# A change to a kernel

A Trainium2 kernel in Tile for eight cores. Each change is traced through the code before it is run; then its result is given, and at the end why.

## The inputs

From the reference program:

~~~python
D_MODEL = 1024
BATCH = 1
SEQ = 512
DEPTH = 2
N_META = 16
ATT_BLOCK = 128
ATT_HEADS = 16
ATT_HEAD_DIM = 64
DN_HEADS = 8
DN_HEAD_DIM = 128
DN_CONV = 4
DN_CHUNK = 64
FFN_DIM = 2816
FFN_CONV = 3
N_ATTN_LAYERS = (DEPTH + 1) // 2
N_DN_LAYERS = DEPTH // 2
ATT_HD = ATT_HEADS * ATT_HEAD_DIM
DN_HD = DN_HEADS * DN_HEAD_DIM
ATT_IN = 4 * ATT_HD + ATT_HEADS
DN_IN = 4 * DN_HD + 2 * DN_HEADS
EPS = 1e-6
NEG = -1e30
kernel_name = "fox_gdn_hybrid_trunk"
_drawn_inputs = setup_float32
def setup_float32(seed: int = 0) -> dict:
    key = jax.random.key(0)
    ks = jax.random.split(key, 24)
    D = D_MODEL
    nrm = lambda k, shape, s: jax.random.normal(k, shape, jnp.float32) * s
    gain = lambda k, shape: 1.0 + 0.1 * jax.random.normal(k, shape, jnp.float32)
    dt = jnp.exp(jax.random.uniform(ks[12], (N_DN_LAYERS, DN_HEADS), jnp.float32,
                                    np.log(1e-3), np.log(1e-1)))
    return {
        "x": nrm(ks[0], (BATCH, SEQ, D), 1.0),
        "meta_tokens": nrm(ks[1], (N_META, D), 1.0),
        "norm_mix_pre": gain(ks[2], (DEPTH, D)),
        "norm_mix_post": gain(ks[3], (DEPTH, D)),
        "norm_ffn_pre": gain(ks[4], (DEPTH, D)),
        "norm_ffn_post": gain(ks[5], (DEPTH, D)),
        "attn_w_in": nrm(ks[6], (N_ATTN_LAYERS, D, ATT_IN), D ** -0.5),
        "attn_b_forget": jax.random.uniform(ks[7], (N_ATTN_LAYERS, ATT_HEADS), jnp.float32, 2.0, 6.0),
        "attn_q_norm": gain(ks[8], (N_ATTN_LAYERS, ATT_HEAD_DIM)),
        "attn_k_norm": gain(ks[9], (N_ATTN_LAYERS, ATT_HEAD_DIM)),
        "attn_w_out": nrm(ks[10], (N_ATTN_LAYERS, ATT_HD, D), ATT_HD ** -0.5),
        "dn_w_in": nrm(ks[11], (N_DN_LAYERS, D, DN_IN), D ** -0.5),
        "dn_conv": nrm(ks[13], (N_DN_LAYERS, DN_CONV, 3 * DN_HD), DN_CONV ** -0.5),
        "dn_a_log": jnp.log(jax.random.uniform(ks[14], (N_DN_LAYERS, DN_HEADS), jnp.float32, 1.0, 16.0)),
        "dn_dt_bias": dt + jnp.log(-jnp.expm1(-dt)),
        "dn_o_norm": gain(ks[15], (N_DN_LAYERS, DN_HEAD_DIM)),
        "dn_w_out": nrm(ks[16], (N_DN_LAYERS, DN_HD, D), DN_HD ** -0.5),
        "ffn_w_up": nrm(ks[17], (DEPTH, D, 2 * FFN_DIM), D ** -0.5),
        "ffn_conv": nrm(ks[18], (DEPTH, FFN_CONV, 2 * FFN_DIM), FFN_CONV ** -0.5),
        "ffn_w_down": nrm(ks[19], (DEPTH, FFN_DIM, D), FFN_DIM ** -0.5),
    }
def setup_float32(seed=0):
    import zlib
    import numpy as np
    out = dict(_drawn_inputs(seed))
    spreads = {}
    factors = {}
    for name, (base, spread) in spreads.items():
        noise = np.random.default_rng([zlib.crc32(name.encode()), seed]).standard_normal(out[name].shape)
        drawn = base * np.exp(spread * noise) if base else spread * noise
        out[name] = __import__('jax').numpy.asarray(drawn.astype(out[name].dtype))
    for name, factor in factors.items():
        out[name] = (out[name] * factor).astype(out[name].dtype)
    return out
def setup_inputs():
    return {k: jnp.asarray(v).astype(jnp.bfloat16) for k, v in setup_float32(0).items()}
~~~

## The kernel

This version passes the check below. Parts that the changes do not touch are left out, as marked.

~~~python
import contextlib
from concourse import bass, mybir
F32 = mybir.dt.float32
I32 = mybir.dt.int32
BF = mybir.dt.bfloat16
AF = mybir.ActivationFunctionType
OP = mybir.AluOpType
AX = mybir.AxisListType
G = [list(range(8))]
EPS = 1e-6
NEG = -1e30
RK, RA, RB = 1.59495378e9, -2.25330471, 2.28251846
DBG = None
REC = None
MANUAL = ("PE", "Activation", "DVE")
NWARM = 84
ORDER = """
in x1 vA x1 wm*2 x0 co wm qkA1 dnB1 atA0 vB qkB0 p1 fiA x1 atB0 wm*4 x1 atB1 x0 wm qkA0 pvB wm atA1 qkB1 wm x1 x0 x1
wm*2 x0 in wm in x0 p1 qkA1 re qkA0*3 qkB0 p1 vB qkA0 vA wm qkB1 qkA1 qkB0 qkA1*2 qkB0 qkB1 vB prA1m vA qkA0 qkA1
qkB1 wm*2 qkB0 qkB1 vA atB0 prA0f vA atB1 vB vA co vA*2 atA0 vB*2 vA upB0 atA1 vA*2 qkB0 vB ga atB0 atB1 wm vB
atB0*2 ga atA0 atB0 atB1 wm vB atB1 wm*2 atB1 ga pvA wm atA1 prA0m dnA0 vB prA1f wm vB atA1 ga atB0 ga vB wm*4 qkB1
wm ga*3 atB1 atB0 atB1 ga atB1 atB0*2 atA1*2 x0 atA0 wm atA0 wm atA0 atB1 atA1 atB0 wm atA0 atB0*2 atB1 atB0 atA0 wm
# ... lines 23 to 43 left out
def input_shard_spec():
    return {}
class Sched:
    def __init__(self, nc):
        self.nc = nc
        self.tasks, self.events, self.pe, self.dve, self.now = {}, {}, 0.0, 0.0, 0.0
        self.log, self.cur = [], None
    def spawn(self, name, gen, rank=5, t=None):
        assert name not in self.tasks, name
        self.tasks[name] = [self.now if t is None else t, (rank, len(self.tasks)), gen, None, self.cur]
    def set(self, name, after=0.0):
        self.events[name] = self.now + after
        if REC is not None:
            REC["ev"][name] = self.cur
# ... lines 58 to 114 left out
def pec(n, cols):
    return n * max(cols, 64) / 2300
class Half:
    def __init__(self, s, c0, L, C, blocks, b0):
        self.s, self.c0, self.L, self.C = s, c0, L, C
        self.n = L // 8
        self.blocks = blocks
        self.b0 = b0
        self.nc = -(-L // C)
        self.ct = [min(C, L - i * C) for i in range(self.nc)]
    def __repr__(self):
        return self.s
HA = Half("A", 0, 256, 128, [128, 128], 0)
HB = Half("B", 256, 272, 96, [96, 96, 80], 2)
HS = [HA, HB]
BS = [0, 128, 256, 352, 448, 528]
def kernel(tc, ins, outs):
# ... lines 132 to 134 left out
    V, P = nc.vector, nc.gpsimd
    class A_:
        last = []
        @staticmethod
        def _run(f, *a, **k):
            i = f(*a, **k)
            A_.last = A_.last[-5:] + [i]
            return i
        @staticmethod
        def activation(*a, **k):
            return A_._run(nc.scalar.activation, *a, **k)
        @staticmethod
        def copy(*a, **k):
            return A_._run(nc.scalar.copy, *a, **k)
        @staticmethod
        def mul(*a, **k):
            return A_._run(nc.scalar.mul, *a, **k)
    def dump(name, ap):
        if DBG is None:
            return
        d = nc.dram_tensor("dbg_" + name, list(ap.shape), ap.dtype)
        nc.sync.dma_start(out=d[:], in_=ap)
        DBG[name] = "dbg_" + name
    paced = []
    SYNC = mybir.DependencyInfo(mybir.DependencyClass.Sync, mybir.DependencyReason.DATA)
    held, hold = [], []
    def sync(out, in_):
        if hold:
            held.append(lambda: nc.sync.dma_start(out=out, in_=in_))
            return None
        return nc.sync.dma_start(out=out, in_=in_)
    def load(out, in_, depth=2):
        if hold:
            held.append(lambda: load(out, in_, depth))
            return None
        d = nc.sync.dma_start(out=out, in_=in_)
        if len(paced) >= depth:
            tc.add_manual_dep(d.ins, paced[-depth].ins.name, SYNC, reason="pace")
        paced.append(d)
        return d
    NOSYNC = mybir.DependencyInfo(mybir.DependencyClass.NoSync, mybir.DependencyReason.DATA)
    epoch = {"load": None, "users": []}
    SETS = {AF.Ln: ("natural_log_exp_and_others",), AF.Tanh: ("exp_and_others", "gelu_apprx_tanh_and_others"),
            AF.Exp: ("natural_log_exp_and_others", "exp_and_others"), AF.Gelu_apprx_tanh: ("gelu_apprx_tanh_and_others",)}
    def table(name):
        if epoch.get("name") == name:
            return
        i = nc.scalar.preload_act_table_set(name)
        for u in epoch["users"] + A_.last + ([epoch["load"]] if epoch["load"] is not None else []):
            tc.add_manual_dep(i.ins, u.ins.name, NOSYNC, reason="table")
        epoch["load"], epoch["users"], epoch["name"] = i, [], name
    def act(out, in_, func, **k):
        if epoch.get("name") not in SETS[func]:
            table(SETS[func][0])
        i = nc.scalar.activation(out, in_, func, **k)
        tc.add_manual_dep(i.ins, epoch["load"].ins.name, NOSYNC, reason="table")
        epoch["users"].append(i)
        return i
# ... lines 193 to 198 left out
    ):
        ep_c = tc.sbuf_pool(name="ep", bufs=1)
        ep = ep_c.__enter__()
        def ps(shape=None, dt=F32):
            return pp.tile(shape or [128, 512], dt, name="ps", tag="ps", bufs=8)
        def mm(o, l, r, s=True, e=True):
            return nc.tensor.matmul(o, l, r, start=s, stop=e)
        def tmp(shape, dt, name, tag=None, bufs=2):
            early = name[:2] in ("xn", "rq", "lf", "ch", "nc", "PT", "os", "mx", "mn") or name in ("sq", "rc")
            return (ep if early else sp).tile(shape, dt, name=name, tag=tag or name, bufs=bufs)
        x = ins["x"][0]
        meta = ins["meta_tokens"]
        xr = ep.tile([64, 1024], BF, name="xr")
        mt = ep.tile([16, 1024], BF, name="mt")
        w0 = wp.tile([128, 8, 516], BF, name="w0")
        win = ins["attn_w_in"][0].rearrange("(k p) c -> p k c", p=128)
        ident = cp.tile([128, 128], BF, name="ident")
        V.memset(ident[:], 1.0)
        P.affine_select(out=ident[:], in_=ident[:], pattern=[[-1, 128]], compare_op=OP.is_equal, fill=0.0, base=0, channel_multiplier=1)
        prm1 = cp.tile([16, 128], BF, name="prm1")
        prmq = cp.tile([2, 128], BF, name="prmq")
        prm2 = cp.tile([49, 128], BF, name="prm2")
        bfr = cp.tile([1, 2], BF, name="bfr")
        bf2 = cp.tile([1, 2], BF, name="bf2")
        fcr = cp.tile([12, 352], BF, name="fcr")
        dcr = cp.tile([4, 3, 128], BF, name="dcr")
# ... lines 225 to 239 left out
        def load_params():
            for j, n in enumerate(["norm_mix_post", "norm_ffn_pre", "norm_ffn_post"]):
                sync(out=prm2[j * 16:j * 16 + 16, :], in_=ins[n].rearrange("l (k p) -> (l k) p", p=128))
            sync(out=prm2[48:49, :], in_=ins["dn_o_norm"][0:1, :])
            sync(out=bf2[:, 0:1], in_=ins["dn_a_log"][0:1, bass.ds(pid, 1)])
            sync(out=bf2[:, 1:2], in_=ins["dn_dt_bias"][0:1, bass.ds(pid, 1)])
            for l in range(2):
                for gu in range(2):
                    r = (l * 2 + gu) * 3
                    sync(out=fcr[r:r + 3, :], in_=ins["ffn_conv"][l][:, bass.ds(pid * 352 + gu * 2816, 352)])
            sync(out=dcr[:], in_=ins["dn_conv"][0].rearrange("t (s c) -> t s c", s=3)[:, :, bass.ds(pid * 128, 128)])
        def load_wo(l, src):
            t = wp.tile([128, 8, 1024], BF, name=f"wo{l}", tag="wo")
            src = src.rearrange("(k p) n -> p k n", p=128)
            for k in range(8):
                load(t[:, k], src[:, k])
            return t
        wo0 = load_wo(0, ins["attn_w_out"][0])
        load_params()
        cat = nc.dram_tensor("cat", [128, 1024], BF)
        sync(out=cat[0:16, :], in_=meta[:, :])
        sync(out=cat[16:128, :].rearrange("(r a) c -> r a c", a=16), in_=x[0:224, :].rearrange("(r b a) c -> r b a c", b=2, a=16)[:, 1])
        xo = [ep.tile([H.n, 1024], BF, name=f"xo{H.s}") for H in HS]
# ... lines 263 to 265 left out
        def load_up(l):
            t = wp.tile([128, 8, 704], BF, name=f"up{l}")
            src = ins["ffn_w_up"][l].rearrange("(k p) c -> p k c", p=128)
            for k in range(0, 8, 2):
                for gu in range(2):
                    load(t[:, k:k + 2, gu * 352:gu * 352 + 352], src[:, k:k + 2, bass.ds(pid * 352 + gu * 2816, 352)])
            return t
        def load_down(l):
            t = wp.tile([128, 3, 1024], BF, name=f"down{l}")
            for m in range(3):
                n = 128 if m < 2 else 96
                load(t[0:n, m], ins["ffn_w_down"][l][bass.ds(pid * 352 + m * 128, n), :])
            return t
        up0 = load_up(0)
        dw0 = load_down(0)
        w1 = wp.tile([128, 8, 512], BF, name="w1")
        win1 = ins["dn_w_in"][0].rearrange("(k p) c -> p k c", p=128)
        wba = wp.tile([128, 8, 2], BF, name="wba")
# ... lines 284 to 290 left out
        blk64 = cp.tile([128, 128], BF, name="blk64")
# ... lines 292 to 294 left out
        warm = cp.tile([128, 512], BF, name="warm")
        V.memset(warm[:], 0.0)
        onesD = cp.tile([128, 128], BF, name="onesD")
        V.memset(onesD[:], 1.0 / 1024)
        onerow = cp.tile([1, 128], BF, name="onerow")
        V.memset(onerow[:], 1.0)
        epsrow = cp.tile([1, 64], BF, name="epsrow")
        V.memset(epsrow[:], EPS)
        epsc = cp.tile([128, 2], F32, name="epsc")
# ... lines 304 to 307 left out
        maskU = cp.tile([128, 128], BF, name="maskU")
        triw = cp.tile([128, 272], BF, name="triw")
        mall = cp.tile([34, 1], F32, name="mall")
# ... lines 311 to 313 left out
        pc = cp.tile([128, 128], F32, name="pc")
        scb = cp.tile([128, 4], F32, name="scb")
        gq8 = cp.tile([128, 1], F32, name="gq8")
        gok = cp.tile([128, 1], F32, name="gok")
        ealog = cp.tile([128, 1], F32, name="ealog")
        fcc = cp.tile([128, 3, 12], F32, name="fcc")
        dcc = cp.tile([128, 12], F32, name="dcc")
        dgs = cp.tile([128, 12, 128], BF, name="dgs")
# ... lines 322 to 338 left out
        def params2():
# ... lines 340 to 345 left out
            V.tensor_copy(scb[:, 2:4], t[:, 0:2])
            act(ealog[:], scb[:, 2:3], AF.Exp)
            t = ps([128, 3, 12], BF)
            for m in range(3):
                M = 128 if m < 2 else 96
                nc.tensor.transpose(t[0:M, m], fcr[:, m * 128:m * 128 + M], ident[0:12, 0:12])
            V.tensor_copy(fcc[:, 0:2], t[:, 0:2])
            V.tensor_copy(fcc[0:96, 2], t[0:96, 2])
            t = ps([128, 3, 4], BF)
            for s in range(3):
                nc.tensor.transpose(t[:, s], dcr[:, s], ident[0:4, 0:4])
            V.tensor_copy(dcc[:], t[:].rearrange("p s t -> p (s t)"))
        def rsqrt(dst, src, shape, nm):
            y = tmp(shape, F32, "rsy" + nm)
            q = tmp(shape, F32, "rsq" + nm)
            V.tensor_scalar(y[:].bitcast(I32), src.bitcast(I32), -0.5, RK, OP.mult, OP.add)
            yield 0, 0.12, 0.1
            V.tensor_tensor(q[:], y[:], y[:], OP.mult)
            yield 0, 0.12, 0.1
            V.tensor_tensor(q[:], q[:], src, OP.mult)
            yield 0, 0.12, 0.1
            h2 = tmp(shape, F32, "rsh" + nm)
            V.scalar_tensor_tensor(h2[:], q[:], RA, q[:], OP.add, OP.mult)
            yield 0, 0.12, 0.1
            V.scalar_tensor_tensor(dst, h2[:], RB, y[:], OP.add, OP.mult)
            yield 0, 0.12, 0.1
        wos, ups, dws = (wo0, wo1), (up0, up1), (dw0, dw1)
        aT = ep.tile([128, 8, 528], BF, name="aT")
        ms = ep.tile([128, 6], F32, name="ms")
        def gains(w):
            return pc[:, 0:8].unsqueeze(2).to_broadcast([128, 8, w])
        def t_x(i):
# ... lines 378 to 381 left out
            sq = ep.tile([n, 1024], BF, name=f"xn{i}")
            A_.activation(sq[:, 0:512], src[:, 0:512], AF.Square, scale=1.0 / 32, accum_out=m2[:, 0:1])
            V.scalar_tensor_tensor(sq[:, 512:], src[:, 512:], 1.0 / 1024, src[:, 512:], OP.mult, OP.mult, accum_out=m2[:, 1:2])
            yield 0, 0
            V.tensor_tensor(m, m2[:, 0:1], m2[:, 1:2], OP.add)
            act(m, m, AF.Ln, bias=eps[0:n])
            act(m, m, AF.Exp, scale=-0.5)
            yield 0, 0
            d = ep.tile([n, n], BF, name=f"dg{i}")
# ... lines 391 to 402 left out
            for H, c, w in ((HA, 0, 30), (HB, 30, 34)):
                a = ep.tile([128, 8, w], BF, name="xt" + H.s)
# ... lines 405 to 409 left out
            for f in held:
                d = f()
                if last is None:
                    tc.add_manual_dep(d.ins, made.ins.name, SYNC, reason="pace")
                else:
                    tc.add_manual_dep(d.ins, last.ins.name, NOSYNC, reason="pace")
# ... lines 416 to 418 left out
            for H, a, w in parts:
                c = 16 if H is HA else H.c0
                pairs.append((a[:], aT[:, :, c:c + 8 * w].rearrange("p k (r t) -> p k r t", t=w)))
            exchange(*pairs, repeat="R p k f -> S p k R f")
# ... lines 423 to 425 left out
        def t_warm():
            for _ in range(NWARM):
                mm(ps()[:], ident[:], warm[:])
                yield 0.26, 2.5
        qa = ep.tile([128, 2, 528], BF, name="qa")
        ka = ep.tile([128, 2, 528], BF, name="ka")
        P.memset(ka[96:128], 1.0)
        va = ep.tile([128, 5, 2, 65], BF, name="va")
        gate = ep.tile([128, 5, 128], BF, name="gate")
        zf = ep.tile([128, 5, 2], F32, name="zf")
        lfx = ep.tile([128, 5, 2, 34], BF, name="lfx")
        car = ep.tile([34, 1], F32, name="car")
        ogs = [ep.tile([128, 128], BF, name=f"og{b}") for b in range(5)]
        sch = Sched(nc)
        ev = sch.set
        def t_init():
            V.memset(qa[64:128], 1.0)
            yield 0, 0
            V.memset(ka[64:96], 0.0)
            yield 0, 0
            V.memset(va[:, :, :, 64:65], 2.0)
            V.memset(zf[:], 0.0)
            V.memset(lfx[:], 0.0)
            ev("init")
            yield 0, 0
        def t_qk(H, s):
            cs = slice(H.c0, H.c0 + H.L)
            yield "meta"
            yield ("x", H)
            p = ps()
            for k in range(8):
                mm(p[:, 0:H.L], w0[:, k, s * 128:(s + 1) * 128], aT[:, k, cs], k == 0, k == 7)
            sq = tmp([128, 272], BF, "sq")
            A_.activation(sq[:, 0:H.L], p[:, 0:H.L], AF.Square)
            yield pec(8, H.L), 0.45
            yield "pq"
            p2 = ps()
            mm(p2[:, 0:H.L], blk64[:], sq[:, 0:H.L])
            r = tmp([128, 272], F32, "rqk")
            act(r[:, 0:H.L], p2[:, 0:H.L], AF.Ln, bias=eps)
            act(r[:, 0:H.L], r[:, 0:H.L], AF.Exp, scale=-0.5)
            gc = gq8[:] if s == 0 else pc[:, 66:67]
            dst = qa if s == 0 else ka
# ... lines 469 to 473 left out
        def t_v(H):
# ... lines 475 to 478 left out
            for j, nb in enumerate(H.blocks):
                b = H.b0 + j
                p = ps()
                for k in range(8):
                    mm(p[0:nb, 0:258], aT[:, k, BS[b]:BS[b] + nb], w0[:, k, 256:514], k == 0, k == 7)
                V.tensor_tensor(zf[0:nb, b], p[0:nb, 256:258], scb[0:nb, 0:2], OP.add)
                V.tensor_copy(va[0:nb, b, :, 0:64], p[0:nb, 0:128].rearrange("p (h d) -> p h d", h=2))
                A_.copy(ogs[b][0:nb], p[0:nb, 128:256])
# ... lines 487 to 489 left out
            nb = len(H.blocks)
            lf = tmp([128, 3, 2], F32, "lf")
            A_.activation(lf[:, 0:nb], zf[:, bs], AF.Abs)
            act(lf[:, 0:nb], lf[:, 0:nb], AF.Exp, scale=-1.0)
            act(lf[:, 0:nb], lf[:, 0:nb], AF.Ln, bias=one)
            ev(("ln", H))
            V.scalar_tensor_tensor(lf[:, 0:nb], zf[:, bs], 0.0, lf[:, 0:nb], OP.min, OP.subtract)
            hi = tmp([128, 3, 2], BF, "lfh")
            V.tensor_copy(hi[:, 0:nb], lf[:, 0:nb])
            for d in range(2):
# ... lines 500 to 502 left out
            yield 0, 2.2
            yield "c0"
            p = ps()
            for j, kb in enumerate(H.blocks):
                for e in range(2):
                    c = BS[H.b0 + j] - H.c0
                    mm(p[0:34, c:H.L], lfx[0:kb, H.b0 + j, e, :], triw[0:kb, 0:H.L - c], j == 0 and e == 0, j == nb - 1 and e == 1)
            c = p[0:34, 0:H.L]
            chi = tmp([34, 272], BF, "chi", bufs=1)
            ncf = tmp([34, 272], F32, "ncf", bufs=1)
            if H is HA:
                A_.activation(chi[:, 0:H.L], c, AF.Copy, scale=-1.0)
                V.tensor_scalar(ncf[:, 0:H.L], c, -1.0, None, OP.mult)
                V.tensor_copy(car[:], p[0:34, H.L - 1:H.L])
            else:
                V.tensor_scalar(ncf[:, 0:H.L], c, car[:], -1.0, OP.add, OP.mult)
                A_.copy(chi[:, 0:H.L], ncf[:, 0:H.L])
            for hh in range(2):
                r = slice(32 * hh, 32 * hh + 2)
                V.scalar_tensor_tensor(ka[64:66, hh, H.c0:H.c0 + H.L], chi[r, 0:H.L], mall[r], ncf[r, 0:H.L], OP.mult, OP.add)
            yield pec(4, 200), 1.6
            ev(("c", H))
        def t_gates():
            yield ("ln", HA)
            yield ("ln", HB)
            table("exp_and_others")
            for b in range(5):
                nb = BS[b + 1] - BS[b]
                act(gate[0:nb, b], ogs[b][0:nb], AF.Tanh, scale=0.5)
                V.tensor_scalar(gate[0:nb, b], gate[0:nb, b], 1.0, None, OP.add)
                yield 0, 0
            yield 0, 0
            ev("exp")
        def t_res():
            yield "exp"
            yield "ld"
            for H, t in zip(HS, xo):
                p = ps([128, 8, 34], BF)
                for k in range(8):
                    nc.tensor.transpose(p[:, k, 0:H.n], t[:, k * 128:(k + 1) * 128], ident[0:H.n, 0:H.n])
                h = ap.tile([128, 8, H.n], F32, name=f"h0{H.s}", tag="h" + H.s, bufs=2)
                V.tensor_copy(h[:], p[:, :, 0:H.n])
                H.h = h
                yield pec(8, 64), 0
            ev("res")
        def t_params():
            yield "exp"
# ... lines 550 to 562 left out
        def t_att(H, hh):
            c0, L, nb = H.c0, H.L, len(H.blocks)
            tg = f"{H.s}{hh}"
            mns = []
            mxps = []
            if H is HB:
# ... lines 569 to 571 left out
                for j, nq in enumerate(H.blocks):
                    b = H.b0 + j
                    mxp = tmp([128, 2], F32, "mxp" + tg, bufs=3)
                    s0 = ps()
                    mm(s0[0:nq, 0:256], qa[0:66, hh, BS[b]:BS[b] + nq], ka[0:66, hh, 0:256])
# ... lines 577 to 582 left out
            yield "exp"
            yield "c0"
            for j, nq in enumerate(H.blocks):
                b = H.b0 + j
                ql = qa[0:66, hh, BS[b]:BS[b] + nq]
                s1 = ps()
                d0 = BS[b] - c0
                if d0:
                    mm(s1[0:nq, 0:d0], ql, ka[0:66, hh, c0:c0 + d0])
                dg = s1[0:nq, d0:d0 + nq]
                mm(dg, ql, ka[0:66, hh, BS[b]:BS[b] + nq], True, False)
                mm(dg, ident[0:nq, 0:nq], maskU[0:nq, 0:nq], False, True)
                mn = tmp([128, 1], BF, "mn" + tg, bufs=3)
                if H is HB:
                    mxp = mxps[j]
# ... lines 598 to 605 left out
            for mn, d0, nq in mns:
                mm(pr[96:97, d0:d0 + nq], mn[0:nq], ident[0:nq, 0:nq])
            A_.copy(qa[96:97, hh, c0:c0 + L], pr[96:97, 0:L])
            yield pec(3, 64) + 0.1, 0.5
            if hh == 0:
                H.pt = ep.tile([128, 2 * (H.b0 + nb), 272], BF, name="pt" + H.s, tag="pt" + H.s)
# ... lines 612 to 615 left out
            for b in range(H.b0 + nb):
                kb = BS[b + 1] - BS[b]
                q0 = max(BS[b], c0)
                N = c0 + L - q0
                s2 = ps()
# ... lines 621 to 628 left out
                pt = H.pt[:, 2 * b + hh]
                act(pt[0:kb, 0:N], s2[0:kb, 0:N], AF.Exp)
                H.PT[hh, b] = (pt, q0)
                yield pec(1, N) + 0.05, 0.1
            yield 0, 0.4
            ev(("pt", H, hh))
        def t_pv(H):
# ... lines 636 to 639 left out
            ob = ap.tile([128, 8, H.n], BF, name="ob" + H.s, tag="ob" + H.s)
            obf = ob[:].rearrange("p r t -> p (r t)")
            osbs = []
            for j, nq in enumerate(H.blocks):
                b = H.b0 + j
                osb = tmp([128, 128], BF, "osb", bufs=3)
                po = ps([128, 2, 65])
                for hh in range(2):
                    for kbi in range(b + 1):
                        kb = BS[kbi + 1] - BS[kbi]
                        pt, q0 = H.PT[hh, kbi]
                        mm(po[0:nq, hh], pt[0:kb, BS[b] - q0:BS[b] - q0 + nq], va[0:kb, kbi, hh, :], kbi == 0, kbi == b)
                rc = tmp([128, 2], F32, "rc", bufs=4)
                V.reciprocal(rc[0:nq], po[0:nq, :, 64])
                for hh in range(2):
# ... lines 655 to 658 left out
            for osb, b, nq in osbs:
                t = ps([128, 128], BF)
                nc.tensor.transpose(t[:, 0:nq], osb[0:nq, :], ident[0:nq, 0:nq])
                A_.copy(obf[:, BS[b] - H.c0:BS[b] - H.c0 + nq], t[:, 0:nq])
                yield 0.05, 0
            yield 0, 0.4
# ... lines 665 to 670 left out
        def exchange(*pairs, **pat):
            turn.append(0)
            with tc.collective(replica_groups=G, shared_outs=[d for _, d in pairs], sems=len(pairs), stream=len(turn) % 2) as cc:
                incs = [cc.remote_dma_broadcast_einops(d, s, remote_sem=r, **pat) for (s, d), r in zip(pairs, cc.sems)]
                for (_, d), r, inc in zip(pairs, cc.sems, incs):
                    cc.wait_inc(r, inc, acquire=[d])
        def send_heads(H, ob, l):
            H.oT = ap.tile([128, 8, H.n], BF, name="oT" + H.s, tag="oT" + H.s)
            exchange((ob[:], H.oT[:]), rearrange="R p S f -> S p R f")
        def gather(H, an):
            g = ap.tile([128, 8, 8, H.n], BF, name="g" + H.s, tag="g" + H.s)
            exchange((an[:], g[:]), repeat="R p k f -> S p k R f")
            H.g = g[:].rearrange("p k r f -> p k (r f)")
        def t_proj(H, l, ffn):
            n = H.n
            gpost, gpre = (48 + 8 * l, 8 if l == 0 else None) if ffn else (16 + 8 * l, 32 + 8 * l)
            def gcol(base):
                return pc[:, base:base + 8].unsqueeze(2).to_broadcast([128, 8, n])
            yield ("part", H, l) if ffn else ("oT", H, l)
            p = ps()
            f = p[:, 0:8 * n].rearrange("p (k t) -> p k t", k=8)
            if ffn:
                for r in range(8):
                    mm(p[:, 0:8 * n], ident[:], H.part[:, r], r == 0, r == 7)
                yield pec(8, 8 * n), 0
            else:
                for m in range(8):
                    for k in range(8):
                        mm(f[:, m], wos[l][:, k, m * 128:(m + 1) * 128], H.oT[:, k, :], k == 0, k == 7)
                    yield pec(8, n), 0
            yield "params"
            yield "res"
            sch.spawn(f"po{H.s}{l}{'mf'[ffn]}", t_post(H, l, ffn, f, gpost, gpre, gcol), 0)
        def t_post(H, l, ffn, f, gpost, gpre, gcol):
            n = H.n
            def stat(src):
                sq = tmp([128, 8, n], BF, "sqn" + H.s)
                A_.activation(sq[:], src, AF.Square)
                return sq
            def stat2(sq):
                p = ps()
                mm(p[:, 0:n], onerow[:], epsrow[:, 0:n], True, False)
                for k in range(8):
                    mm(p[:, 0:n], onesD[:], sq[:, k, :], False, k == 7)
                r = tmp([128, n], F32, "rst" + H.s)
                yield pec(9, n), 0.1
                yield from rsqrt(r[:], p[:, 0:n], [128, n], H.s)
                return r[:].unsqueeze(1).to_broadcast([128, 8, n])
            sq = stat(f)
            fg = tmp([128, 8, n], F32, "fg" + H.s)
            V.tensor_tensor(fg[:], f, gcol(gpost), OP.mult)
            yield 0, 0.5, 0.01
            r = yield from stat2(sq)
            V.tensor_tensor(fg[:], fg[:], r, OP.mult)
            if gpre is None:
                hb = ap.tile([128, 8, n], BF, name="hb" + H.s)
                V.tensor_tensor(hb[:], H.h[:], fg[:], OP.add)
                H.hb = hb
                yield 0, 0.1, 0.7
                ev(("out", H))
                return
            yield 0, 0.1, 0.35
            hn = ap.tile([128, 8, n], F32, name="hn", tag="h" + H.s, bufs=2)
            V.tensor_tensor(hn[:], H.h[:], fg[:], OP.add)
            H.h = hn
            sq = stat(hn[:])
            hg = tmp([128, 8, n], F32, "hg" + H.s)
            V.tensor_tensor(hg[:], hn[:], gcol(gpre), OP.mult)
            yield 0, 0.4, 0.35
            r = yield from stat2(sq)
            an = ap.tile([128, 8, n], BF, name="an", tag="an" + H.s)
            V.tensor_tensor(an[:], hg[:], r, OP.mult)
            yield 0, 0.1, 0.35
            gather(H, an)
            yield 0, 2.9
            ev(("g", H, l, ffn))
        gbs = {}
        for H in HS:
            gbs[H] = ap.tile([128, 3, H.L], BF, name="gb" + H.s)
        ucs = [ap.tile([128, 530], BF, name=f"uc{i}") for i in range(6)]
        for u in ucs:
            V.memset(u[:, 0:2], 0.0)
        PEC = [(m, 0) for m in range(3)] + [(2, 1)]
        fdg = cp.tile([128, 2, 4, 3, 128], BF, name="fdg")
        def make_fdg(l):
            for i, (m, gu) in enumerate(PEC):
                M = 128 if m < 2 else 96
                for tp in range(3):
                    c = (l * 2 + gu) * 3 + tp
                    V.tensor_scalar(fdg[0:M, l, i, tp, 0:M], ident[0:M, 0:M], fcc[0:M, m, c:c + 1], None, OP.mult)
                yield 0, 0
        def t_up(H, l):
            n, L, c0 = H.n, H.L, H.c0
            gb = gbs[H]
            yield ("g", H, l, False)
            yield ("fdg", l)
            if l == 0:
                yield "expdone"
            if H is HB:
                yield ("up", l)
            g, up = H.g, ups[l]
            table("gelu_apprx_tanh_and_others")
            res = {}
            def conv(m, gu):
                M = 128 if m < 2 else 96
                u = ucs[m * 2 + gu]
                p = ps()
                for tp in range(3):
                    mm(p[0:M, 0:L], fdg[0:M, l, PEC.index((m, gu)), tp, 0:M], u[0:M, tp + c0:tp + c0 + L], tp == 0, tp == 2)
                if gu == 0:
                    gl = tmp([128, 272], F32, "gl" + H.s)
                    act(gl[0:M, 0:L], p[0:M, 0:L], AF.Gelu_apprx_tanh)
                    res[m, 0] = gl[0:M, 0:L]
                else:
                    res[m, 1] = p[0:M, 0:L]
            def prod(m):
                M = 128 if m < 2 else 96
                V.tensor_tensor(gb[0:M, m, :], res[m, 0], res[m, 1], OP.mult)
            for m in range(3):
                M = 128 if m < 2 else 96
                for gu in range(2):
                    p = ps()
                    c = gu * 352 + m * 128
                    for k in range(8):
                        mm(p[0:M, 0:L], up[:, k, c:c + M], g[:, k, :], k == 0, k == 7)
                    u = ucs[m * 2 + gu]
                    A_.copy(u[0:M, 2 + c0:2 + c0 + L], p[0:M, 0:L])
                    yield pec(8, L), 0
                    if (m, gu) in PEC:
                        if gu == 1:
                            conv(m, 0)
                            yield pec(3, L), 0.15
                            conv(m, gu)
                            yield pec(3, L), 0
                    else:
                        cw = fcc[0:M, m, (l * 2 + gu) * 3:(l * 2 + gu) * 3 + 3]
                        y = tmp([128, 272], F32, "y" + H.s)
                        A_.mul(y[0:M, 0:L], p[0:M, 0:L], cw[:, 2:3])
                        for tp in (1, 0):
                            V.scalar_tensor_tensor(y[0:M, 0:L], u[0:M, tp + c0:tp + c0 + L], cw[:, tp:tp + 1], y[0:M, 0:L], OP.mult, OP.add)
                        res[m, 1] = y[0:M, 0:L]
                    if gu == 1:
                        if m < 2:
                            conv(m, 0)
                            yield pec(3, L), 0, 1.15
                        prod(m)
            ev(("up", l))
            if H is HB:
                ev(("upB", l))
                if l == 0:
                    table("natural_log_exp_and_others")
            yield 0, 0.5, 0.35
            ev(("gb", H, l))
        def t_down(H, l):
            n, L = H.n, H.L
            gb = gbs[H]
            yield ("gb", H, l)
            part = ap.tile([128, 8, 8, n], BF, name="ps" + H.s, tag="ps" + H.s)
            for m in range(8):
                p = ps()
                for kt in range(3):
                    K = 128 if kt < 2 else 96
                    mm(p[:, 0:L], dws[l][0:K, kt, m * 128:(m + 1) * 128], gb[0:K, kt, :], kt == 0, kt == 2)
                (A_.copy if m % 2 else V.tensor_copy)(part[:, :, m, :], p[:, 0:L].rearrange("p (r t) -> p r t", t=n))
                yield pec(3, L), 0
            yield 0, 0.4
            recv = ap.tile([128, 8, 8 * n], BF, name="pr" + H.s, tag="pr" + H.s)
            exchange((part[:].rearrange("p r m t -> p r (m t)"), recv[:]), rearrange="R p S f -> S p R f")
            H.part = recv
            yield 0, 3.0
            ev(("part", H, l))
        trs = cp.tile([128, 128], BF, name="trs")
        ones1 = cp.tile([128, 128], BF, name="ones1")
        maskA = cp.tile([128, 128], BF, name="maskA")
        bands = {b: cp.tile([128, 128], BF, name=f"band{b}") for b in (16, 32, 64)}
        offs = {b: cp.tile([128, 128], BF, name=f"off{b}") for b in (16, 32, 64)}
        tri = triw
        ntri = cp.tile([128, 128], BF, name="ntri")
        def t_const():
            P.affine_select(out=triw[:], in_=triw[:], pattern=[[1, 272]], compare_op=OP.is_ge, fill=0.0, base=0, channel_multiplier=-1)
            for r in (1, 33):
                P.affine_select(out=mall[:], in_=mall[:], pattern=[[0, 1]], compare_op=OP.not_equal, fill=-1.0, base=-r, channel_multiplier=1)
            P.affine_select(out=maskU[:], in_=maskU[:], pattern=[[-1, 128]], compare_op=OP.is_ge, fill=NEG, base=0, channel_multiplier=1)
            yield 0, 0
            ev("c0")
            yield "exp"
            V.memset(ones1[:], 1.0)
            P.memset(trs[:], 1.0)
            P.affine_select(out=trs[:], in_=trs[:], pattern=[[-1, 128]], compare_op=OP.is_gt, fill=0.0, base=0, channel_multiplier=1)
            yield 0, 0
            P.memset(maskA[:], 0.0)
            P.affine_select(out=maskA[:], in_=maskA[:], pattern=[[-1, 128]], compare_op=OP.is_gt, fill=NEG, base=0, channel_multiplier=1)
            yield 0, 0
            for b, m in bands.items():
                P.memset(m[:], 1.0)
                v = m[:].rearrange("p (a c) -> p a c", c=b)
                P.affine_select(out=v, in_=v, pattern=[[-b, 128 // b], [0, b]], compare_op=OP.is_ge, fill=0.0, base=0, channel_multiplier=1)
                P.affine_select(out=v, in_=v, pattern=[[b, 128 // b], [0, b]], compare_op=OP.is_ge, fill=0.0, base=b - 1, channel_multiplier=-1)
                yield 0, 0
            for b in (16, 32, 64):
                P.tensor_tensor(offs[b][:], (ones1 if b == 64 else bands[2 * b])[:], bands[b][:], OP.subtract)
            P.tensor_scalar(ntri[:], triw[:, 0:128], -1.0, None, OP.mult)
            ev("const")
        pools = {}
        def t_front(H):
            yield ("g", H, 0, True)
            if H is HA:
                yield ("upB", 0)
                ep_c.__exit__(None, None, None)
                pools["c"] = tc.sbuf_pool(name="gp", bufs=1)
                pools["gp"] = gp = pools["c"].__enter__()
                pools["ncs"] = [gp.tile([128, 531], BF, name=f"nc{s}") for s in range(3)]
                for u in pools["ncs"]:
                    P.memset(u[:, 0:3], 0.0)
            else:
                yield ("fr", HA)
                yield ("tanh", HA)
            gp = pools["gp"]
            L, C, n = H.L, H.C, H.nc
            T = n * C
            g = H.g
            pb = ps()
            for b in range(n):
                for k in range(8):
                    mm(pb[0:H.ct[b], 2 * b:2 * b + 2], g[:, k, b * C:b * C + H.ct[b]], wba[:, k, :], k == 0, k == 7)
            yield pec(8 * n, 64), 0
            sch.spawn("de" + H.s, t_dec(H, pb), 3, sch.pe)
            H.act, H.ntanh = {}, 0
            yield "dgs"
            yield "const"
            for s in (1, 0, 2):
                p = ps()
                for k in range(8):
                    mm(p[:, 0:L], w1[:, k, s * 128:(s + 1) * 128], g[:, k, :], k == 0, k == 7)
                (V.tensor_copy if s == 1 else A_.copy)(pools["ncs"][s][:, 3 + H.c0:3 + H.c0 + L], p[:, 0:L])
                yield pec(8, L), 0, 0.35 if s == 1 else 0
                sch.spawn(f"cv{H.s}{s}", t_conv(H, s), 3, sch.pe + 0.45)
            ev(("fr", H))
            yield ("lnd", H)
            p = ps()
            for k in range(8):
                mm(p[:, 0:L], w1[:, k, 384:512], g[:, k, :], k == 0, k == 7)
            th = tmp([128, 272], BF, "th")
            act(th[:, 0:L], p[:, 0:L], AF.Tanh, scale=0.5)
            og = tmp([128, 272], F32, "og")
            A_.mul(og[:, 0:L], p[:, 0:L], gok[:])
            H.sog = gp.tile([128, T], BF, name="sog" + H.s)
            V.scalar_tensor_tensor(H.sog[:, 0:L], th[:, 0:L], 1.0, og[:, 0:L], OP.add, OP.mult)
            H.ntanh += 1
            yield pec(8, L), 0.8
            if H.ntanh == 4:
                ev(("tanh", H))
        def t_conv(H, s):
            gp = pools["gp"]
            L, T = H.L, H.nc * H.C
            u = pools["ncs"][s]
            p2 = ps()
            for tp in range(4):
                mm(p2[:, 0:L], dgs[:, 4 * s + tp], u[:, tp + H.c0:tp + H.c0 + L], tp == 0, tp == 3)
            yield pec(4, L), 0
            yield ("lnd", H)
            th = tmp([128, 272], BF, "th")
            act(th[:, 0:L], p2[:, 0:L], AF.Tanh, scale=0.5)
            a = gp.tile([128, T], BF, name=f"act{s}" + H.s)
            if T > L:
                P.memset(a[:, L:T], 0.0)
            V.scalar_tensor_tensor(a[:, 0:L], th[:, 0:L], 1.0, p2[:, 0:L], OP.add, OP.mult)
            H.act[s] = a
            H.ntanh += 1
            if H.ntanh == 4:
                ev(("tanh", H))
            yield 0, 0.4, 0.4
            ev(("act", H, s))
        def t_dec(H, pb):
            gp = pools["gp"]
            L, C, n = H.L, H.C, H.nc
            T = n * C
            def new(nm, shape, dt=BF):
                return gp.tile(shape, dt, name=nm + H.s)
            yield 0, 0.2
            bac = new("bac", [C, n, 2], F32)
            if H.ct[-1] < C:
                V.memset(bac[:, n - 1], 0.0)
                V.tensor_copy(bac[:, 0:n - 1], pb[0:C, 0:2 * n - 2].rearrange("p (b c) -> p b c", c=2))
                V.tensor_copy(bac[0:H.ct[-1], n - 1], pb[0:H.ct[-1], 2 * n - 2:2 * n])
            else:
                V.tensor_copy(bac[:], pb[0:C, 0:2 * n].rearrange("p (b c) -> p b c", c=2))
            za = new("za", [C, n], F32)
            zb = new("zb", [C, n], F32)
            A_.activation(za[:], bac[:, :, 1], AF.Abs, bias=scb[0:C, 3:4])
            act(za[:], za[:], AF.Exp, scale=-1.0)
            if H is HA:
                act(za[:], za[:], AF.Ln, bias=one[0:C])
            H.beta = new("beta", [C, n], F32)
            act(H.beta[:], bac[:, :, 0], AF.Exp, scale=-1.0)
            table("exp_and_others")
            ev(("lnd", H))
            V.tensor_scalar(zb[:], bac[:, :, 1], scb[0:C, 3:4], 0.0, OP.add, OP.max)
            yield 0, 1.3, 0.2
            if H is HB:
                u = new("lu", [C, n], F32)
                V.tensor_scalar(u[:], za[:], 2.0, None, OP.add)
                V.reciprocal(u[:], u[:])
                V.tensor_tensor(u[:], u[:], za[:], OP.mult)
                u2 = new("lu2", [C, n], F32)
                V.tensor_tensor(u2[:], u[:], u[:], OP.mult)
                yield 0, 0.4, 0.4
                t = new("lt", [C, n], F32)
                V.tensor_scalar(t[:], u2[:], 1.0 / 13, None, OP.mult)
                for c in (11, 9, 7, 5, 3):
                    V.scalar_tensor_tensor(t[:], t[:], 1.0 / c, u2[:], OP.add, OP.mult)
                    yield 0, 0.12, 0.07
                V.scalar_tensor_tensor(t[:], t[:], 1.0, u[:], OP.add, OP.mult)
                V.scalar_tensor_tensor(zb[:], t[:], 2.0, zb[:], OP.mult, OP.add)
            else:
                V.tensor_tensor(zb[:], zb[:], za[:], OP.add)
            gg = new("gg", [C, n], F32)
            V.tensor_scalar(gg[:], zb[:], ealog[0:C], -1.0, OP.mult, OP.mult)
            ghl = new("ghl", [C, 2, n])
            V.tensor_copy(ghl[:, 0], gg[:])
            V.tensor_tensor(ghl[:, 1], gg[:], ghl[:, 0], OP.subtract)
            gbc = new("gbc", [C, 2, n, 128])
            V.tensor_copy(gbc[:], ghl[:].unsqueeze(3).to_broadcast([C, 2, n, 128]))
            V.tensor_scalar(H.beta[:], H.beta[:], 1.0, None, OP.add)
            V.reciprocal(H.beta[:], H.beta[:])
            yield 0, 0.5, 1.1
            H.dA = new("dA", [C, n, C])
            H.dT = new("dT", [C, n, C])
            for dst, tr in ((H.dA, False), (H.dT, True)):
                p = ps()
                for b in range(n):
# ... lines 1002 to 1011 left out
                    else:
                        mm(d, maskU[0:C, 0:C], ident[0:C, 0:C], False, True)
                act(dst[:].rearrange("p b c -> p (b c)"), p[0:C, 0:T], AF.Exp)
                yield pec(5 * n, C), 0
                if not tr:
# ... lines 1017 to 1022 left out
                    H.ex = new("ex", [C, 2 * n], F32)
                    act(H.ex[:], pcs[0:C, 0:2 * n], AF.Exp)
                    H.egl = new("egl", [128, n], F32)
                    act(H.egl[:], pcs[:, 2 * n:3 * n], AF.Exp)
                    yield pec(6, 64), 0
                    ev(("dec", H), 0.3)
# ... lines 1029 to 1032 left out
            H.egb = new("egb", [128, T])
            act(H.egb[:], pg[:, 0:T], AF.Exp)
            yield pec(2 * n, C), 0.7
            ev(("dec2", H))
        def t_chunk(H):
            yield ("act", H, 1)
            yield ("dec", H)
            gp = pools["gp"]
            L, C, n = H.L, H.C, H.nc
            T = n * C
            tg = H.s
            def new(nm, shape, dt=BF, tag=None, bufs=1):
                return gp.tile(shape, dt, name=nm + tg, tag=(tag or nm) + tg, bufs=bufs)
            def bc(m):
                return m[0:C, 0:C].unsqueeze(1).to_broadcast([C, n, C])
            k = H.act[1]
            pk = ps()
            for b in range(n):
# ... lines 1051 to 1053 left out
            for b in range(n):
                junk = tmp([128, 128], BF, "junkv")
                V.scalar_tensor_tensor(junk[0:C, 0:C], pk[0:C, b * C:(b + 1) * C], 1.0, ident[0:C, 0:C], OP.mult, OP.mult, accum_out=ssk[:, b:b + 1])
            t = ps([128, n, 128], BF)
# ... lines 1058 to 1060 left out
            A_.copy(krow[:].rearrange("p b c -> p (b c)"), t[0:C].rearrange("p b c -> p (b c)"))
            V.tensor_scalar(ssk[:], ssk[:], 4 * EPS, None, OP.add)
            arow = new("arow", [C, n], F32)
            V.reciprocal(arow[:], ssk[:])
# ... lines 1065 to 1067 left out
            A = new("Am", [C, n, C])
# ... lines 1069 to 1082 left out
            for b in (16, 32, 64):
                Ets[b] = new(f"Et{b}", [C, n, C])
                P.tensor_tensor(Ets[b][:], A[:], bc(offs[b]), OP.mult)
            def bmm(l, r, add=None):
                p = ps()
                for b in range(n):
                    d = p[0:C, b * C:(b + 1) * C]
                    if add is not None:
                        mm(d, ident[0:C, 0:C], add[:, b], True, False)
                    mm(d, l[:, b], r[:, b], add is None, True)
                return p[0:C, 0:T]
            def flat(t):
                return t[:].rearrange("p b c -> p (b c)")
# ... lines 1096 to 1120 left out
            def cb(m):
                return m.unsqueeze(2).to_broadcast([C, n, 128])
# ... lines 1123 to 1127 left out
            for b in (16, 32, 64):
                R = new(f"R{b}", [C, n, C], tag="r", bufs=2)
                A_.mul(flat(R), bmm(Ets[b], X), -1.0)
                yield pec(n, C), 0.5
                Xn = new(f"X{b}", [C, n, C], tag="y", bufs=2)
# ... lines 1133 to 1137 left out
                X = Xn
# ... lines 1139 to 1141 left out
            W = new("W", [C, n, 128])
            for dst, r in ((W, nkb), (H.U0, vb)):
# ... lines 1144 to 1147 left out
                if dst is W:
                    A_.mul(d, p[0:C, 0:n * 128], -1.0)
                else:
                    V.tensor_copy(d, p[0:C, 0:n * 128])
# ... lines 1152 to 1156 left out
            for b in range(n):
                V.scalar_tensor_tensor(H.TT[:, b], ident[:], H.egl[:, b:b + 1], p[:, b * 128:(b + 1) * 128], OP.mult, OP.add)
            p = ps()
            for b in range(n):
                mm(p[:, b * C:(b + 1) * C], W[:, b], H.QT[:, b])
            H.Z = new("Z", [128, T])
            V.tensor_tensor(H.Z[:], p[:, 0:T], H.qd[:], OP.add)
            yield pec(2 * n, 128), 0.6
            ev(("chunk", H))
        def t_vq(H, vb, vrow):
            gp = pools["gp"]
            C, n = H.C, H.nc
            T = n * C
            tg = H.s
            yield ("act", H, 2)
            yield ("act", H, 0)
            yield ("dec2", H)
            q, k, v = H.act[0], H.act[1], H.act[2]
            t3 = ps([128, n, 128], BF)
            for b in range(n):
# ... lines 1177 to 1183 left out
            H.QT = gp.tile([C, n, C], BF, name="QT" + tg)
            V.tensor_tensor(H.QT[:].rearrange("p b c -> p (b c)"), pk[0:C, 0:T], H.dT[:].rearrange("p b c -> p (b c)"), OP.mult)
            H.qd = gp.tile([128, T], BF, name="qd" + tg)
            P.tensor_tensor(H.qd[:], q[:], H.egb[:], OP.mult)
            sqq = tmp([128, 288], BF, "sqq" + tg, bufs=1)
            A_.activation(sqq[:, 0:T], q[:], AF.Square)
            yield pec(n, 128), 0.6
# ... lines 1191 to 1195 left out
            H.qe = gp.tile([C, n], F32, name="qe" + tg)
            V.tensor_scalar(H.qe[:], pq[0:C, 0:n], 4 * EPS, 128 * EPS, OP.add, OP.mult)
            yield pec(n, 64), 0
            ev(("qe", H))
        def t_scan(H):
# ... lines 1201 to 1206 left out
            S = pools.get("S")
            ob = ap.tile([128, 8, H.n], BF, name="ob1" + tg, tag="ob" + tg)
            obf = ob[:].rearrange("p r t -> p (r t)")
            var = gp.tile([C, n], F32, name="var" + tg)
            po = ps()
            for b in range(n):
                sl = slice(b * C, (b + 1) * C)
                S0 = S
                if not (H is HB and b == n - 1):
# ... lines 1216 to 1219 left out
                    S = gp.tile([128, 128], BF, name=f"S{tg}{b}")
# ... lines 1221 to 1225 left out
                yield pec(4, 128), 0.3
                junk = tmp([128, 128], BF, "junk")
                A_.activation(junk[0:C], o, AF.Square, scale=128 ** -0.5, accum_out=var[:, b:b + 1])
            pools["S"] = S
            ev(("state", H))
            yield ("qe", H)
            yield 0, 0.4, 0.01
            V.tensor_tensor(var[:], var[:], H.qe[:], OP.add)
            ro = gp.tile([C, n], F32, name="ro" + tg)
            yield from rsqrt(ro[:], var[:], [C, n], "o" + tg)
            orow = gp.tile([C, n, 128], BF, name="orow" + tg)
# ... lines 1237 to 1246 left out
        def t_final(H):
# ... lines 1248 to 1254 left out
            yt = [op.tile([n, 512], BF, name=f"yt{H.s}{j}") for j in range(2)]
            ya = [op.tile([n, 8, 512], BF, name=f"ya{H.s}{j}") for j in range(2)]
# ... lines 1257 to 1266 left out
            for j, a in enumerate(pools["ya"]):
                o = out[0][:, j * 512:(j + 1) * 512]
                for d in (nc.scalar.dma_start(out=o[0:16, :], in_=a[16:32, 0]),
                          nc.sync.dma_start(out=o[16:240].rearrange("(r p) f -> p r f", p=HA.n), in_=a[:, 1:8])):
                    tc.add_manual_dep(d.ins, made.ins.name, SYNC, reason="pace")
# ... lines 1272 to 1276 left out
        for H in HS:
            for s in range(2):
                sch.spawn(f"qk{H.s}{s}", t_qk(H, s))
        for H in HS:
# ... lines 1281 to 1288 left out
        for H in HS:
# ... lines 1290 to 1303 left out
        for H in HS:
# ... lines 1305 to 1311 left out
~~~

## The check

Each version is built for the chip and then run in the instruction-level simulator with its race detector on. The run must end, and the outputs must be finite and agree with the reference within bounds. A version can fail by a data race, a semaphore race, a deadlock, NaN or inf, wrong values, a read of memory that it has not written, or a refusal by the build. The simulator fills memory that was never written with NaN and refuses most reads of bytes that still belong to an earlier tile. Tile gives a tile its slot at its first write; tiles of one tag take their slots in the order in which the code first writes them, while other ready work may be reordered; a deadlock over slots is found when the kernel is built. The race detector takes semaphore waits and drains, with what follows from them, as order. Queue order serves between TensorE's matmuls and transposes, except in the row-tile case below; on another engine it does not order a compute instruction's write after an earlier compute instruction's read, whatever the distance. It also counts as data races, when nothing orders them, two engines on one PSUM bank and 32-partition quadrant, reads included; two matmuls from different row tiles of one tiling mode into one bank and quadrant; and two Pool instructions in which different Q7 cores both read or both write the same 16 partitions, the cores being counted from each operand's start partition. A wait on an engine's compute instruction covers its earlier compute instructions. Most reads of SBUF or PSUM bytes last written under another tensor's name are refused, padding included.

## Change 1, to the kernel above

~~~diff
--- before.py
+++ after.py
@@ -750,7 +750,7 @@
         ucs = [ap.tile([128, 530], BF, name=f"uc{i}") for i in range(6)]
         for u in ucs:
             V.memset(u[:, 0:2], 0.0)
-        PEC = [(m, 0) for m in range(3)] + [(2, 1)]
+        PEC = [(2, 0), (2, 1)]
         fdg = cp.tile([128, 2, 4, 3, 128], BF, name="fdg")
         def make_fdg(l):
             for i, (m, gu) in enumerate(PEC):
@@ -802,6 +802,13 @@
                             yield pec(3, L), 0.15
                             conv(m, gu)
                             yield pec(3, L), 0
+                    elif gu == 0:
+                        cw = fcc[0:M, m, (l * 2 + gu) * 3:(l * 2 + gu) * 3 + 3]
+                        y = tmp([128, 272], F32, "yp" + H.s)
+                        A_.mul(y[0:M, 0:L], p[0:M, 0:L], cw[:, 2:3])
+                        for tp in (1, 0):
+                            P.scalar_tensor_tensor(y[0:M, 0:L], u[0:M, tp + c0:tp + c0 + L], cw[:, tp:tp + 1], y[0:M, 0:L], OP.mult, OP.add)
+                        res[m, 0] = y[0:M, 0:L]
                     else:
                         cw = fcc[0:M, m, (l * 2 + gu) * 3:(l * 2 + gu) * 3 + 3]
                         y = tmp([128, 272], F32, "y" + H.s)
@@ -811,8 +818,8 @@
                         res[m, 1] = y[0:M, 0:L]
                     if gu == 1:
                         if m < 2:
-                            conv(m, 0)
-                            yield pec(3, L), 0, 1.15
+                            act(res[m, 0], res[m, 0], AF.Gelu_apprx_tanh)
+                            yield 0, 0, 1.15
                         prod(m)
             ev(("up", l))
             if H is HB:
@@ -917,9 +924,9 @@
             H.sog = gp.tile([128, T], BF, name="sog" + H.s)
             V.scalar_tensor_tensor(H.sog[:, 0:L], th[:, 0:L], 1.0, og[:, 0:L], OP.add, OP.mult)
             H.ntanh += 1
-            yield pec(8, L), 0.8
             if H.ntanh == 4:
                 ev(("tanh", H))
+            yield pec(8, L), 0.8
         def t_conv(H, s):
             gp = pools["gp"]
             L, T = H.L, H.nc * H.C
~~~

### Trace

1. The diff, hunk by hunk.
 - `PEC` shrinks from four pairs to `[(2, 0), (2, 1)]`. It sets the loop of `make_fdg`, the `PEC.index` lookups and the branch choice in `t_up`. The tile `fdg` keeps shape [128, 2, 4, 3, 128].
 - A new branch `elif gu == 0` covers m = 0, 1. It allocates `y` under tag `"yp" + H.s` (fp32, 272 columns, two buffers), fills it by `A_.mul` from PSUM and adds two taps with `P.scalar_tensor_tensor`.
 - For m < 2, `conv(m, 0)` becomes a Gelu in place on `res[m, 0]`, and the following yield keeps 1.15 but drops its PE cost.
 - In `t_front`, the `H.ntanh == 4` test moves ahead of the last yield.

2. The `PEC` indices. `make_fdg(l)` now runs i = 0 for (2, 0) and i = 1 for (2, 1), with M = 96, taps 0 to 2. It writes `fdg[0:96, l, 0..1, tp, 0:96]`. Is any slot read that is no longer written? The only reader is `conv`, through `fdg[0:M, l, PEC.index((m, gu)), tp, 0:M]`. It is called only from `if (m, gu) in PEC: if gu == 1`, with m = 2: `conv(2, 0)` reads index 0 and `conv(2, 1)` reads index 1. Slots 2 and 3 are neither written nor read. The scalar columns remain c = (2l + gu)·3 + tp, so layer 1 uses 6 to 11 of 12. The index check closes at `PEC.index`.

3. The branch walk. At m = 0, gu = 0 the code takes the new branch and sets `res[0, 0]`. At gu = 1 it takes the old `else` and sets `res[0, 1]`; then Gelu runs in place, a yield, and `prod(0)`. At m = 1 the same happens. At m = 2, gu = 0 only the copy into `ucs[4]` happens; at gu = 1 both convs run, then `prod(2)`. Every `res` key is set before `prod` reads it.

4. Is the new convolution the same function? `A_.mul(y, p, cw[:, 2:3])` applies tap 2 to the current position, which `A_.copy(u[0:M, 2 + c0:...], p)` puts at column 2 + c0. The Pool steps add `u[tp + c0]` times `cw[tp]` for tp = 1, 0. The old matmul summed `u[tp + c0]` over taps 0, 1, 2. The terms are the same, apart from tap 2 using fp32 p in place of its bf16 copy, which removes a rounding. `cw` starts at (l·2 + 0)·3, the gate row set, as `fcr` is loaded by `r = (l * 2 + gu) * 3`. Gelu then follows the sum and precedes the product, as before. Values agree.

5. Are the Pool operands legal? The output and in1 are `y`, SBUF fp32; in0 is `u`, SBUF bf16; the scalar is `fcc`, SBUF fp32 [128, 1]. No PSUM tensor reaches Pool; p is read by ScalarE only. Starts are partition 0 and offsets are whole elements: 4-byte steps for `y`, 2-byte for `u`. The Trainium skill's GPSIMD engine reference says Pool cannot access PSUM and names `tensor_tensor` among its elementwise operations; it does not say whether the two-operation scalar-tensor form is refused there. No printed line refuses it, so a small risk remains for the build.

6. Order around the Pool chain. ScalarE writes `y`, Pool tp = 1 reads and rewrites it, Pool tp = 0 does so again, ScalarE Gelu rewrites it, VectorE reads it in `prod`. Each crossing is a dependency on a named tile, and Tile makes the semaphores. Could the two Pool instructions race between Q7 cores? The GPSIMD reference warns that consecutive Pool instructions are no barrier when a different core wrote the partitions. All operands here start at partition 0 with 128 partitions, so core k serves 16k to 16k + 15 in both, and the read-after-write on `y` is tracked as well. No pair of different cores meets on one group.

7. Reads of `u`. For HA, c0 = 0: tap 0 covers columns 0 to 255 and tap 1 covers 1 to 256. Columns 0, 1 come from `V.memset(u[:, 0:2], 0.0)` and 2 to 257 from the ScalarE copy. For HB, c0 = 256, L = 272: tap 0 covers 256 to 527 and tap 1 covers 257 to 528. Columns 256, 257 are HA's tail, and `yield ("up", l)` makes HA's code come first; 258 to 529 are HB's own. All are within 530. In layer 1 HA overwrites 2 to 257 while HB's layer 0 Pool taps read 256, 257; that is a write after a read on one tile across engines, which Tile tracks. `fcc` is already read by `make_fdg`, and `yield ("fdg", l)` stands before `t_up`. Written-bytes check: closed.

8. Slots of `yp`. Tags differ per half. In one layer tiles for m = 0 and m = 1 take both buffers; layer 1, m = 0 needs the first back, whose last reader is `prod(0)` of layer 0. That reader is emitted earlier and needs nothing from the later tile. Could the two crossings to Pool form a cycle with the manual orders of PE, Activation and DVE? Pool waits on earlier `A_.mul`, and Gelu on earlier Pool work. Every edge runs forward in emission order, so none closes a cycle.

9. PSUM. p of gu = 0 has two readers, the copy and the mul, both on ScalarE. The removed conv tiles for m = 0, 1 took a `ps` slot each, so there are fewer tiles over eight banks. No new engine pair shares a bank.

10. The activation table. `act(..., AF.Gelu_apprx_tanh)` checks `epoch["name"]` and calls `table` if another task changed the set. The mul goes through `A_`, whose last instructions are joined to a switch. HB's later `table("natural_log_exp_and_others")` depends on `epoch["users"]`, which now includes the in-place Gelu.

11. The moved event. The count reaches four through three `t_conv` and one `t_front`. Before, `t_front` tested after its yield; now it tests right after its own increment. If it is the last of four, `ev(("tanh", H))` comes one step earlier; if a conv is last, that conv sets it. The event is set in either case, and `H.sog` has already been emitted. HB's front waits on `("tanh", HA)`, and an earlier release exposes no unwritten tile: all four tanh activations have been emitted by then.

12. Emission count. `t_up` keeps its number of yields, while `make_fdg` falls from four to two per layer. Whether the hidden `run` and `step` tolerate a task ending early against `ORDER` cannot be read, so that is left open.

13. Space. `yp` adds 272·4·2 = 2176 bytes per half, 4352 in all, per partition. The pool lines are left out in part, so no total can be formed. The old `gl` tag remains for m = 2 and saves nothing.

14. Weighing. The riskiest new access is Pool's read-modify-write of `y` between two ScalarE steps; the single named tile and its tracked dependencies close it. Reads of `u` at the half seam close with `yield ("up", l)`. What remains is possible only, not shown: a build refusal over the Pool instruction, over 4352 bytes, or over the fixed order. The forecast is a pass.

Verdict before the run: it passes the check (chance of passing: 71 in 100).

### Result

The version was refused by the build.

~~~text
   ValueError: I-1166: Engine Pool is invalid for TensorScalarPtr instruction. Must be DVE. A scalar_tensor_tensor runs only on the Vector engine (DVE), and the compiler refuses the program. Use nc.vector.scalar_tensor_tensor
~~~

## Trying a fix

The build refuses a TensorScalarPtr instruction on engine Pool and says that `scalar_tensor_tensor` runs only on DVE. Step 5 of the trace left this open as a small risk, then weighed it too lightly. The new branch `elif gu == 0` sets it off: for m = 0 and 1 it issues `P.scalar_tensor_tensor` for tp = 1 and 0, with P bound to `nc.gpsimd`. No other printed line issues this form through P. The repair can issue these two taps on an engine that has the form, while leaving them off TensorE. VectorE has it, and the branch for gu = 1 already uses it there on the same kinds of operand. A multiply and an add through `P.tensor_tensor` would need another fp32 tile and twice the Pool instructions, with no printed space total to cover it.

~~~diff
--- before.py
+++ after.py
@@ -808,5 +808,5 @@
                         A_.mul(y[0:M, 0:L], p[0:M, 0:L], cw[:, 2:3])
                         for tp in (1, 0):
-                            P.scalar_tensor_tensor(y[0:M, 0:L], u[0:M, tp + c0:tp + c0 + L], cw[:, tp:tp + 1], y[0:M, 0:L], OP.mult, OP.add)
+                            V.scalar_tensor_tensor(y[0:M, 0:L], u[0:M, tp + c0:tp + c0 + L], cw[:, tp:tp + 1], y[0:M, 0:L], OP.mult, OP.add)
                         res[m, 0] = y[0:M, 0:L]
                     else:
~~~

The refused form leaves Pool, and VectorE already runs it with the same operand shapes and dtypes for gu = 1. The gate taps stay off TensorE, and `y` crosses from ScalarE to VectorE and back under tracked dependencies. No tile is added by the patch, but the change's 4352 bytes for `yp` were perhaps never tested. The shorter `make_fdg` against `ORDER` and the earlier `tanh` event also remain. These are possible rather than likely, so a pass is expected. Chance of passing: 82 in 100.

The patched version passed the check.

The run confirms that with both gate taps on `V` the build accepts the version and the check passes; on a chip it was not run. The patch cures the fault. It gives up the part of the change that used Pool: VectorE now takes those taps for m = 0 and 1, though TensorE stays free of them. The passing run also covers the space for `yp`, the shorter `make_fdg` and the moved event, none of them tested alone.

## Why change 1 failed

The deciding rule comes from the message: whether an engine accepts an instruction form is a question of its own, and here the engine and the form settled it: a `scalar_tensor_tensor` runs only on the Vector engine (DVE). SBUF operands, aligned starts and tracked order do not help. Before the change these two gate tiles were convolved by matmuls in `conv(m, 0)`, and the up-projection taps beside them already ran on `V`, so no printed line asked Pool for this form.

On a chip. The build refuses this version, so no program exists and nothing reaches a chip.

The trace in hindsight. Step 5 went wrong. It asked whether the operands were legal, confirmed SBUF and element alignment, then wrote "No printed line refuses it, so a small risk remains for the build". That took the lack of a printed refusal for near acceptance and left the engine's legality unanswered.

The printed code gave a hint, though not proof: every other printed `scalar_tensor_tensor` is issued on `V`, while `P` is given `memset`, `affine_select`, `tensor_tensor` and `tensor_scalar`. That pattern should have raised the risk well above small.

Steps 7 and 8 concern the seam reads of `u` and the slots of `yp`, which the patched version keeps, with the taps on VectorE; it passed. Step 14 named Pool's read-modify-write as the riskiest access, but for its ordering. It listed a build refusal over the Pool instruction as possible only, and forecast a pass.

To carry over. When a change moves `scalar_tensor_tensor` to Pool, check that the engine accepts that instruction, apart from memory and ordering: the build accepts it only on VectorE.
